# A change to a kernel

A Trainium2 kernel in Tile. Each change is traced through the code before it is run; then its result is given, and at the end why.

## The inputs

From the reference program:

~~~python
D_MODEL = 2048
BATCH = 1
SEQ = 256
DEPTH = 1
BRANCH_WIDTH = 1024
N_BRANCH = 3
GLA_HEADS = 4
GLA_DK = 128
GLA_DV = 256
GLA_RANK = 16
GLA_TAU = 16.0
GLA_CHUNK = 64
SWA_Q_HEADS = 16
SWA_KV_HEADS = 2
SWA_HEAD_DIM = 64
SWA_WINDOW = 128
MOBA_HEADS = 8
MOBA_HEAD_DIM = 128
MOBA_BLOCK = 256
MOBA_TOPK = 3
MOBA_Q_CHUNK = 16
DEEPNORM_ALPHA = (2 * DEPTH) ** 0.25
DEEPNORM_BETA = (8 * DEPTH) ** -0.25
LN_EPS = 1e-5
RMS_EPS = 1e-6
IN_SPLITS = (
    GLA_HEADS * GLA_DK, GLA_HEADS * GLA_DK, GLA_HEADS * GLA_DV, GLA_RANK, BRANCH_WIDTH,
    SWA_Q_HEADS * SWA_HEAD_DIM, SWA_KV_HEADS * SWA_HEAD_DIM, SWA_KV_HEADS * SWA_HEAD_DIM, BRANCH_WIDTH,
    MOBA_HEADS * MOBA_HEAD_DIM, MOBA_HEADS * MOBA_HEAD_DIM, MOBA_HEADS * MOBA_HEAD_DIM, BRANCH_WIDTH,
    N_BRANCH * D_MODEL,
)
VALUE_SEGMENTS = (2, 7, 11)
D_IN = sum(IN_SPLITS)
_first_inputs = first_inputs
_narrow_inputs = first_inputs
MIX_WIDTH = D_MODEL
CONV_CH = MIX_WIDTH // 2
CONV_GROUPS = 8
CHUNK = 64
def setup_inputs(seed=0):
    out = dict(first_inputs(seed))
    for name, value in second_inputs(seed + 1).items():
        if name != "x":
            out[name + "_2"] = value
    for name, value in third_inputs(seed + 2).items():
        if name != "x":
            out[name + "_3"] = value
    return out
def setup_inputs(seed=0):
    import zlib
    import numpy as np
    out = dict(_drawn_inputs(seed))
    spreads = {}
    factors = {'swa_sinks': 3.647, 'b_i_3': 6.288}
    for name, (base, spread) in spreads.items():
        noise = np.random.default_rng([zlib.crc32(name.encode()), seed]).standard_normal(out[name].shape)
        drawn = base * np.exp(spread * noise) if base else spread * noise
        out[name] = __import__('jax').numpy.asarray(drawn.astype(out[name].dtype))
    for name, factor in factors.items():
        out[name] = (out[name] * factor).astype(out[name].dtype)
    return out
~~~

## The kernel

This version passes the check below. Parts that the changes do not touch are left out, as marked.

~~~python
import math
from contextlib import ExitStack
import numpy as np
import concourse.bass as bass
import concourse.tile as tile
from concourse import mybir
F32 = mybir.dt.float32
F32R = mybir.dt.float32r
I32 = mybir.dt.int32
AF = mybir.ActivationFunctionType
ALU = mybir.AluOpType
AX = mybir.AxisListType
D = 2048
T = 256
KT = 16
# ... lines 16 to 18 left out
def _units(w):
    K, C = w.shape
    v = w.reshape(K // 256, 2, 128, C // 512, 512).transpose(3, 0, 2, 1, 4)
    return v.reshape(-1, 128, 1024)
def _units_n(w, n):
    K, C = w.shape
    kk = 1024 // n
    v = w.reshape(K // (128 * kk), kk, 128, n).transpose(0, 2, 1, 3)
    return v.reshape(-1, 128, 1024)
def _narrow(w, n=32):
    K, c = w.shape
    o = np.zeros((128, K // 128, n), np.float32)
    o[:, :, :c] = w.reshape(K // 128, 128, c).transpose(1, 0, 2)
    return o.reshape(128, -1)
# ... lines 33 to 38 left out
    return np.take(w, order, axis=axis).reshape(s)
def _constants():
    i = np.arange(128)
    f = []
    f.append(np.eye(128))
    tri = (i[:, None] <= i[None, :]).astype(np.float32)
    f.append(tri)
    f.append(tri / 16.0)
    cm = np.where(i[None, :] <= i[:, None], 0.0, NEG)
    up = np.where(i[None, :] > i[:, None], 0.0, NEG)
    f.append(np.concatenate([cm, np.zeros((128, 128)), cm], 1))
# ... lines 50 to 56 stand in the diff
        seg = i // (2 * hs)
        first = (i % (2 * hs)) < hs
        m.append((seg[:, None] == seg[None, :]) & first[:, None] & ~first[None, :])
    m.append(np.eye(128, dtype=bool))
    return cf, np.concatenate(m, 1).astype(np.int32)
ORDER2 = (("c", 0), ("c", 1), ("q", 0), ("q", 1), ("z", 0), ("z", 1))
NARROW2 = 8 * sum({"c": 2, "q": 3, "z": 1}[kind] for kind, c in ORDER2[:ORDER2.index(("q", 0)) + 1])
# ... lines 64 to 72 left out
CF, CI = _constants()
CF_IDENT, CF_TRI, CF_TRIG, CF_CAUS, CF_SWA, CF_MISC = 0, 128, 256, 384, 768, 1152
def pack(inp):
# ... lines 76 to 78 left out
    a["x_t"] = np.ascontiguousarray(x.reshape(T, KT, 128).transpose(2, 1, 0)).reshape(128, KT * T)
    a["x"] = x.reshape(2, 128, D)
    a["cf"] = CF
# ... lines 82 to 87 left out
    u = [_units(aq), _units(ak), _units(av), _units(_pair_heads(bq, 1)),
         _units_n(np.concatenate([bk, bv], 1), 256),
         _units(cq), _units(ck), _units(cv), _units(ag), _units(_pair_heads(bg, 1)), _units(cg)]
    for m in range(4):
        for n in range(3):
            u.append(_units(mg[:, n * D + m * 512: n * D + m * 512 + 512]))
            u.append(_units(wb[n][:, m * 512:(m + 1) * 512]))
# ... lines 95 to 102 stand in the diff
                              _cols(g["ln_g"][0]), _cols(g["ln_b"][0])], 1)
    a["sinks"] = g["swa_sinks"]
    a["ln_r"] = np.concatenate([g["ln_g"], g["ln_b"]], 0)
    w = g["w_in_2"][0]
    cval, cgate, qw, kw, vw, zw = [w[:, i * 1024:(i + 1) * 1024] for i in range(6)]
    of = {"c": (cgate, cval), "q": (qw, kw, vw), "z": (zw,)}
    u = [_units(m[:, c * 512:c * 512 + 512]) for kind, c in ORDER2 for m in of[kind]]
    wo = g["w_out_2"][0]
    u += [_units(wo[:1024, :1536]), _units(wo[1024:, :1536]), _units(wo[:, 1536:])]
    wgu, wd = g["w_gate_up_2"][0], g["w_down_2"][0]
    for kind, f in _ffn_order(SUPER2):
        if kind == "up":
            u += [_units(wgu[:, f * 512:f * 512 + 512]), _units(wgu[:, 5632 + f * 512:5632 + f * 512 + 512])]
        else:
            u.append(_units(wd[SUPER2[f][0] * 512:(SUPER2[f][-1] + 1) * 512]))
    a["w2"] = np.concatenate(u, 0)
    a["w2n"] = _narrow(w[:, 6144:6160])
    dw = g["conv_dw_w_2"][0]
    gw = g["gdn_conv_w_2"][0]
    a["v2"] = np.concatenate([dw.reshape(31, 8, 128).transpose(2, 1, 0).reshape(128, 248),
                              gw.reshape(4, 24, 128).transpose(2, 1, 0).reshape(128, 96),
                              _cols(g["conv_dw_b_2"][0]), _cols(g["conv_ln_g_2"][0]), _cols(g["conv_ln_b_2"][0]),
                              _cols(g["gdn_norm_w_2"][0]), _cols(g["ln1_g_2"][0]), _cols(g["ln1_b_2"][0]),
                              _cols(g["ln2_g_2"][0]), _cols(g["ln2_b_2"][0])], 1)
    a["gdn_s"] = np.concatenate([g["gdn_A_log_2"], g["gdn_dt_bias_2"]], 1)
    a["ln1_r_2"] = np.concatenate([g["ln1_g_2"], g["ln1_b_2"]], 0)
    a["ln2_r_2"] = np.concatenate([g["ln2_g_2"], g["ln2_b_2"]], 0)
# ... lines 130 to 136 stand in the diff
    u += [_units(wo[:1536, :1536]), _units(wo[1536:, :1536]), _units(wo[:, 1536:])]
    wu, wd = g["w_up_3"][0], g["w_down_3"][0]
    for kind, f in _ffn_order(SUPER3):
        if kind == "up":
            u.append(_units(wu[:, f * 512:f * 512 + 512]))
# ... lines 142 to 148 stand in the diff
    a["bif"] = np.concatenate([g["b_i_3"], g["b_f_3"]], 1)
    a["lam"] = np.concatenate([g["lam_q1_3"], g["lam_k1_3"], g["lam_q2_3"], g["lam_k2_3"]], 1)
    i = np.arange(128, dtype=np.float32)
    d = i[:, None] - i[None, :]
    a["dist"] = np.concatenate([d, d + 128, d], 1)
    a["ln1_r_3"] = np.concatenate([g["ln1_g_3"], g["ln1_b_3"]], 0)
    a["ln2_r_3"] = np.concatenate([g["ln2_g_3"], g["ln2_b_3"]], 0)
# ... lines 156 to 179 left out
class Event(Side):
    def __init__(self):
        super().__init__(None, 0.0)
    def set(self, at):
        self.done, self.ready = True, at
FUNC_SET = {AF.Exp: 0, AF.Ln: 1, AF.Sigmoid: 2, AF.Silu: 3, AF.Sqrt: 4}
class Builder:
    RAW, HL, AHEAD, WINDOW = 5, 4, 3, 4
# ... lines 188 to 194 stand in the diff
    NSPLIT = (1, 1, 2, 2, 2, 2, 2, 2, 2)
    HOP, LAG, FILL, BANKS = 0.3, 3.0, 2.0, 4
    def __init__(self, ctx, tc, ap):
        self.tc, self.ap = tc, ap
        self.nc = Engines(self, tc.nc)
        self.clk = {"P": 0.0, "V": 0.0, "A": 0.0, "G": 0.0}
# ... lines 201 to 212 left out
        self.units, self.i_dma, self.i_split, self.i_use = [], 0, 0, 0
        self.live, self.hl, self.used = {}, {}, {}
    def account(self, key, op, a, k):
        out = a[0] if a else k["out"]
        n = out.free_size()
        ins = [x for x in list(a[1:]) + [k.get("in_"), k.get("in0"), k.get("in1"), k.get("in_values")] if isinstance(x, bass.AP)]
# ... lines 219 to 229 left out
        elif key == "A":
            c = (0.05 if psum else 0.093) + 0.000834 * n + 0.09 * sum(isinstance(k.get(i), bass.AP) for i in ("bias", "scale"))
            if k.get("accum_out") is not None:
                c += 0.093
            fn = FUNC_SET.get(a[2]) if op == "activation" else None
# ... lines 235 to 242 left out
        else:
            c = 0.1 + 0.0022 * n + (0.4 if k.get("op") == ALU.pow else 0.0)
# ... lines 245 to 251 left out
        self.clk[key] = max(self.clk[key], ready) + c
        if s is not None:
            s.ready = self.clk[key] + self.HOP
    def can(self, s):
        e, now = s.next, self.clk["P"]
# ... lines 257 to 259 left out
        if e == "F":
            return max(s.ready if s.key != "V" else 0.0, self.clk["V"]) <= now + self.FILL
        if e == "*":
            return s.ready <= now + 0.3 and min(self.clk["A"], self.clk["V"]) <= min(now + lag, self.hold)
        return (s.ready <= now + 0.3 or s.key == e) and self.clk[e] <= min(now + lag, self.hold)
    def free_bank(self):
        return sum(s.holds for s in self.urgent + self.sides) < self.BANKS
    def advance(self, s):
        self.pick = "V" if s.next in ("V", "F") or (s.next == "*" and self.clk["V"] < self.clk["A"]) else "A"
        self.cur, before = s, self.cur
# ... lines 270 to 296 left out
    def tick(self):
        while True:
            moved = False
            for s in self.active():
                self.start(s)
                if not s.done and not s.blocked() and s.next is not None and self.can(s):
                    self.advance(s)
                    moved = True
            self.sweep()
            if not moved:
                return
    def wait(self, *sides):
        while not all(s.done for s in sides):
            self.tick()
# ... lines 311 to 316 left out
            best = min(act, key=lambda s: max(s.ready, self.clk["P" if s.next == "P" else "A" if s.next in "A*" else
                                                                 "G" if s.next == "G" else "V"]))
            if best.next == "P":
                self.clk["P"] = max(self.clk["P"], best.ready)
            self.advance(best)
            self.sweep()
    def _add(self, q, gen):
        s = Side(gen, self.clk["P"] + self.HOP)
# ... lines 325 to 332 left out
    def copy(self, out, in_, scale=None):
        if self.pick == "V":
            if scale is None:
                self.nc.vector.tensor_copy(out, in_)
            else:
                self.nc.vector.tensor_scalar(out, in_, scale, None, op0=ALU.mult)
        elif scale is None:
            self.nc.scalar.copy(out, in_)
        else:
            self.nc.scalar.activation(out, in_, AF.Copy, scale=scale)
# ... lines 343 to 351 left out
    def const(self, shape, dt=F32, tag=None):
        n = self.name("cst")
        return self.pc.tile(shape, dt, name=n, tag=tag or n)
    def bank(self):
        return self.pm.tile([128, 512], F32, name=self.name("mb"), tag="mb")
# ... lines 357 to 359 left out
    def prefetch(self, upto):
        while self.i_dma < upto:
            src, n = self.units[self.i_dma]
# ... lines 363 to 366 left out
    def get(self, more=True):
        u = self.i_use
        self.i_use += 1
        if more:
            self.ahead(u, u + self.AHEAD + 1)
        hi, lo, at = self.hl.pop(u)
        self.clk["P"] = max(self.clk["P"], at)
        return hi, lo, u
    def ahead(self, u, upto):
        nc, N = self.nc, len(self.units)
        self.prefetch(min(N, self.i_split + self.RAW))
        while self.i_split < min(N, upto) and not (
                self.slow and self.i_split > u or self.press and self.urgent and self.i_split > u + self.NEAR):
            t, n = self.live.pop(self.i_split)
# ... lines 381 to 389 stand in the diff
        self.base = 0.0
    def done_with(self, u):
        self.used[u] = self.clk["P"]
    def gemm_b(self, x, evict, nk=KT, cols=512, k0=0):
# ... lines 394 to 402 stand in the diff
            hi, lo, u = self.get()
            for kk in range(per):
                xh, xl = x(k0 + k)
                i = 0
# ... lines 407 to 414 stand in the diff
                            self.tick()
# ... lines 416 to 421 stand in the diff
        self.base = 0.0
        self.tick()
    def gemm_a(self, x, evict, nk=KT, k0=0, tail=0):
        banks = [[self.bank()], [self.bank() for _ in range(2 if tail else 1)]]
        n = nk // 2
        def part(i, hl, kk, tb, half=None):
            k = 2 * i + kk
            xh, xl = x(k0 + k)
            ts = slice(tb * 128, tb * 128 + 128)
            w = 512 // len(banks[tb])
            for j in range(len(banks[tb])) if half is None else (half,):
                c = kk * 512 + j * w
                for t, (xt, wt) in enumerate(((xh, hl[0]), (xh, hl[1]), (xl, hl[0]))):
                    self.nc.tensor.matmul(banks[tb][j][:, 0:w], xt[:, ts], wt[:, c:c + w], start=(k == 0 and t == 0),
                                          stop=(k == nk - 1 and t == 2), skip_group_check=True)
                self.tick()
        for i in range(n - tail):
            hl = self.get()
# ... lines 440 to 442 left out
            self.done_with(hl[2])
        if tail:
            u = self.i_use
            self.ahead(u + tail, u + tail)
            hls = [self.get(more=False) for i in range(tail)]
# ... lines 448 to 450 left out
            self.hold = self.clk["P"] + tail * 6 * 0.215 - self.HOLD
            self.evict(evict, banks[0][0], 0)
            last = self.LAST
            for i in range(tail):
                for kk in range(2):
                    part(n - tail + i, hls[i], kk, 1, None if i < tail - last else 0)
                if i < tail - last:
                    self.done_with(hls[i][2])
                    if i < tail - self.LATE:
                        self.ahead(hls[i][2] + self.HL, hls[i][2] + self.HL + 1)
            self.evict(evict, banks[1][0], 1, 0)
            for i in range(tail - last, tail):
                for kk in range(2):
                    part(n - tail + i, hls[i], kk, 1, 1)
                self.done_with(hls[i][2])
            self.hold = math.inf
            self.evict(evict, banks[1][1], 1, 256)
        else:
            self.evict(evict, banks[0][0], 0)
            self.evict(evict, banks[1][0], 1)
    def split_pages(self, n):
        return [(self.page([128, 4, 256], F32R), self.page([128, 4, 256], F32R)) for _ in range(n)]
# ... lines 473 to 475 left out
    def split(self, hi, lo, src):
        self.nc.scalar.copy(hi, src)
        self.nc.vector.tensor_tensor(lo, src, hi, op=ALU.subtract)
    class Norm:
        def __init__(self, B, h):
            self.B, self.h = B, h
            self.st = B.const([128, 2, 8, 6], tag="st")
            self.mv, self.rs, self.nm = B.small([128, 2, 2]), B.small([128, 2]), B.small([128, 2])
            self.mean, self.scale = [Event(), Event()], [Event(), Event()]
        def load(self, rows):
            B = self.B
            self.gb = [[B.page([128, 1024]) for _ in range(2)] for _ in range(2)]
            for i in range(2):
                for hf in range(2):
                    B.nc.sync.dma_start(self.gb[i][hf],
                                        rows[i:i + 1, hf * 1024:hf * 1024 + 1024].to_broadcast([128, 1024]))
        def stats(self, s, i, tb, last):
# ... lines 493 to 495 left out
            if last:
                nc.vector.bn_aggr(self.mv[:, tb, :], self.st[:, tb, :, :])
                self.mean[tb].set(B.clk["V"])
                B.base = B.clk["V"]
                B.rsqrt(self.rs[:, tb:tb + 1], self.mv[:, tb, 1:2], 1.0, 1e-5)
                self.scale[tb].set(B.clk["G"] + B.HOP)
# ... lines 502 to 504 left out
        def apply(self, tb, c0, n):
            nc = self.B.nc
            i, s = c0 // 1024, slice(c0 % 1024, c0 % 1024 + n)
# ... lines 508 to 510 left out
            nc.vector.scalar_tensor_tensor(z, z, self.mv[:, tb, 0:1], g, op0=ALU.subtract, op1=ALU.mult)
# ... lines 512 to 527 left out
    def ln_split(self, ln, gcol, bcol):
        nc, h = self.nc, ln.h
        pages = self.split_pages(4)
        of, first, sides = [None] * KT, 0, []
        moved = [Event(), Event()]
        self.press = True
        def shift(tb):
# ... lines 535 to 537 left out
            moved[tb].set(self.cur.ready)
        def scaled(tb, k0, n):
            z = h[tb][k0 // 8][:, k0 % 8 * 128:(k0 % 8 + n) * 128]
            if tb and k0 < self.ZV:
                yield ln.scale[tb]
                yield "V"
                nc.vector.tensor_scalar(z, z, ln.mv[:, tb, 0:1], ln.rs[:, tb:tb + 1], op0=ALU.subtract, op1=ALU.mult)
# ... lines 545 to 548 left out
        def tiles(k0, n):
# ... lines 550 to 555 left out
            for j in range(n):
                for tb in range(2):
                    c = (k0 % 8 + j) * 128
                    nc.tensor.transpose(b[:, j * 256 + tb * 128: j * 256 + tb * 128 + 128],
                                        h[tb][i][:, c:c + 128], self.ident)
            hi, lo = pages[k0 // 4]
            f = self.page([128, n, 256])
            yield "A"
            for j in range(n):
                k = k0 + j
                nc.scalar.activation(hi[:, k % 4, :], b[:, j * 256:j * 256 + 256], AF.Identity, bias=bcol[:, k:k + 1],
# ... lines 567 to 572 left out
            q = slice(k0 % 4, k0 % 4 + n)
            nc.vector.tensor_tensor(lo[:, q, :], f, hi[:, q, :], op=ALU.subtract)
        zs = [[None] * KT, [None] * KT]
# ... lines 576 to 589 left out
        at = self.kt_of(pages)
        def x(k):
            if not of[k].done:
                self.wait(of[k])
            if k == KT - 1:
                self.press = False
            self.clk["P"] = max(self.clk["P"], of[k].ready)
            return at(k)
        return x, sides
    def ln_residual(self, h, rows, sides):
        nc = self.nc
        for half in range(2):
            gb = [self.page([128, 1024]) for _ in range(2)]
            for i in range(2):
                nc.sync.dma_start(gb[i], rows[i:i + 1, half * 1024:half * 1024 + 1024].to_broadcast([128, 1024]))
# ... lines 605 to 607 left out
            self.cur.ready, self.cur.key = max(self.cur.ready, self.clk["P"] + 8.0), None
            for tb in range(2):
                for q in range(2):
                    s = slice(q * 512, q * 512 + 512)
                    yield "F"
                    nc.vector.tensor_tensor(h[tb][half][:, s], h[tb][half][:, s], gb[0][:, s], op=ALU.mult)
# ... lines 614 to 623 stand in the diff
        return t
    def setup(self):
        cf = self.load("cf", list(CF.shape))
        ci = self.load("ci", list(CI.shape), I32)
        self.ident = cf[:, CF_IDENT:CF_IDENT + 128]
        self.tri = cf[:, CF_TRI:CF_TRI + 128]
        self.trig = cf[:, CF_TRIG:CF_TRIG + 128]
        self.m_caus = cf[:, CF_CAUS:CF_CAUS + 384]
        self.m_swa = cf[:, CF_SWA:CF_SWA + 384]
# ... lines 633 to 638 stand in the diff
        f = [self.page([128, 4, 256]) for _ in range(4)]
        for c in range(4):
            self.nc.sync.dma_start(f[c], self.ap["x_t"][:, c * 1024:(c + 1) * 1024].rearrange("p (k t) -> p k t", t=256))
            if c == 0:
                self.prefetch(1)
        self.prefetch(3)
        at, done = self.kt_of(pages), [0]
        self.slow = True
        def x(k):
            while done[0] < min(8, k // 2 + 2):
                c, q = divmod(done[0], 2)
                s = slice(q * 2, q * 2 + 2)
                self.split(pages[c][0][:, s, :], pages[c][1][:, s, :], f[c][:, s, :])
                done[0] += 1
            if self.slow and done[0] == 8:
                self.slow = False
                self.ahead(self.i_use, self.i_use + 2)
            return at(k)
        return x
    def load_h(self):
        h = [[self.page([128, 1024]) for _ in range(2)] for _ in range(2)]
        for tb in range(2):
# ... lines 661 to 663 left out
    def soft_rows(self, S, bias, sink=None, norm=True, P=None):
# ... lines 665 to 669 left out
        for tb, q in enumerate((slice(0, 128), slice(128, 384))):
# ... lines 671 to 696 left out
    def transpose_p(self, P):
        b = self.side_bank()
        for i in range(3):
            self.nc.tensor.transpose(b[:, i * 128:i * 128 + 128], P[:, i * 128:i * 128 + 128], self.ident)
        return b
    def pv(self, o, v0, v1, PT):
        nc = self.nc
        nc.tensor.matmul(o, v0, PT[:, 0:256], start=True, stop=False, skip_group_check=True)
        nc.tensor.matmul(o[:, 128:256], v1, PT[:, 256:384], start=False, stop=True, skip_group_check=True)
    def turn(self, P):
# ... lines 707 to 709 left out
        self.copy(P, b[:, 0:384])
    def attention(self, qT, kT, v0, v1, bias, out):
# ... lines 712 to 716 left out
        yield "P"
        O = self.side_bank()
        self.pv(O[:, 0:256], v0, v1, P)
        yield "*"
        self.copy(out, O[:, 0:256])
# ... lines 722 to 728 stand in the diff
        ln_g, ln_b = v1[:, 50:66], v1[:, 66:82]
# ... lines 730 to 742 stand in the diff
                b = self.side_bank()
                nc.tensor.matmul(b, alrT[:, tb * 128:tb * 128 + 128], wup, start=True, stop=True)
                yield "V"
                l = g[:, tb, :]
                nc.vector.tensor_tensor(l, b, glab, op=ALU.add)
# ... lines 748 to 753 left out
                nc.vector.scalar_tensor_tensor(l, l, 0.0, e, op0=ALU.min, op1=ALU.subtract)
        s_pre = self.add(gla_pre())
        def copy_out(dst, scale):
            def ev(b):
                for i in range(2):
                    d = dst[:, 2 * i:2 * i + 2, :]
                    s = b[i].rearrange("p (a t) -> p a t", t=256)
                    if scale is None:
                        nc.scalar.copy(d, s)
# ... lines 763 to 765 left out
        def copy_v(dst, c):
            return lambda b, tb: nc.scalar.copy(dst[tb][:, c * 512:c * 512 + 512], b)
        self.gemm_b(x, copy_out(aq, 128 ** -0.5))
        self.gemm_b(x, copy_out(ak, None))
        for c in range(2):
            self.gemm_a(x, copy_v(av, c))
        def gla_head(h, out):
# ... lines 773 to 782 left out
            nc.scalar.copy(bT, b[:, 0:256])
            at = self.scr([128, 384])
            nc.gpsimd.memset(at[:, 0:256], 0.0)
            for l, hs in enumerate(LEVELS + (0,)):
                if hs:
# ... lines 788 to 791 left out
                    nc.vector.tensor_tensor(v(E), bv, bv[:, :, hs - 1:hs].to_broadcast([128, n, 2 * hs]),
                                            op=ALU.subtract)
# ... lines 794 to 804 left out
                for tb in range(2):
                    s = slice(tb * 128, tb * 128 + 128)
                    nc.tensor.matmul(b[:, s], lhs[:, s], rhs[:, s], start=True, stop=True)
                yield "V"
                nc.vector.copy_predicated(at[:, 0:256].rearrange("p (a t) -> p a t", t=128),
# ... lines 810 to 821 left out
            self.copy(at[:, 256:384], b[:, 0:128])
            yield "P"
            o = self.side_bank()
            vs = slice(h * 256, h * 256 + 256)
            nc.tensor.matmul(o[:, 0:256], at[:, 0:128], av[0][:, vs], start=True, stop=True)
            nc.tensor.matmul(o[:, 256:512], at[:, 256:384], av[0][:, vs], start=True, stop=False)
            nc.tensor.matmul(o[:, 256:512], at[:, 128:256], av[1][:, vs], start=False, stop=True)
# ... lines 829 to 840 left out
            for hf in range(2):
                for tb in range(2):
                    nc.tensor.transpose(b[:, hf * 256 + tb * 128:hf * 256 + tb * 128 + 128],
                                        ot[tb][:, hf * 128:hf * 128 + 128], self.ident)
            yield "*"
            for hf in range(2):
                self.copy(out[:, hf, :], b[:, hf * 256:hf * 256 + 256], norm_g[:, hf:hf + 1])
        ya = [self.page([128, 4, 256]) for _ in range(2)]
        s_gla = [self.add(gla_head(h, ya[h // 2][:, (h % 2) * 2:(h % 2) * 2 + 2, :])) for h in range(4)]
        bq = [self.page([128, 4, 256]) for _ in range(2)]
        bkv = self.page([128, 2, 256])
        bv = self.page([128, 2, 128])
        for c in range(2):
            self.gemm_b(x, copy_out(bq[c], 64 ** -0.5))
        def ev_kv(b):
            nc.scalar.copy(bkv, b[0].rearrange("p (a t) -> p a t", t=256))
        self.gemm_b(x, ev_kv, cols=256)
        def swa_v():
            yield "P"
            b = self.side_bank()
            for tb in range(2):
                nc.tensor.transpose(b[:, tb * 128:tb * 128 + 128], bkv[:, 1, tb * 128:tb * 128 + 128], self.ident)
            yield "*"
            self.copy(bv, b[:, 0:256].rearrange("p (a t) -> p a t", t=128))
        s_v = self.add(swa_v())
        def swa_pair(j, out):
            PT = []
            for r in range(2):
                rows = slice(r * 64, r * 64 + 64)
                yield "P"
                S = self.side_bank()
                self.qk(S, bq[j // 4][rows, j % 4, :], bkv[rows, 0, :])
# ... lines 873 to 879 left out
            for r in range(2):
                rows = slice(r * 64, r * 64 + 64)
                self.pv(O[rows, 0:256], bv[:, 0, rows], bv[:, 1, rows], PT[r])
            yield "*"
            self.copy(out, O[:, 0:256])
        yb = [self.page([128, 4, 256]) for _ in range(2)]
        s_swa = [self.add(swa_pair(j, yb[j // 4][:, j % 4, :])) for j in range(8)]
        cq = [self.page([128, 4, 256]) for _ in range(2)]
        ck = [self.page([128, 4, 256]) for _ in range(2)]
        cv = [self.page([128, 1024]) for _ in range(2)]
        for c in range(2):
            self.gemm_b(x, copy_out(cq[c], 128 ** -0.5))
        for c in range(2):
            self.gemm_b(x, copy_out(ck[c], None))
        for c in range(2):
            self.gemm_a(x, copy_v(cv, c))
        yc = [self.page([128, 4, 256]) for _ in range(2)]
        s_mob = []
        for h in range(8):
            vs = slice(h * 128, h * 128 + 128)
# ... lines 900 to 902 left out
        def ev_gate(raw, pages):
            def ev(b):
                hi, lo = pages
                s = self.page([128, 4, 256])
                for i in range(2):
                    q = slice(2 * i, 2 * i + 2)
                    nc.scalar.activation(s[:, q, :], b[i].rearrange("p (a t) -> p a t", t=256), AF.Silu)
                for i in range(2):
                    q = slice(2 * i, 2 * i + 2)
                    nc.vector.tensor_tensor(s[:, q, :], s[:, q, :], raw[:, q, :], op=ALU.mult)
                    self.split(hi[:, q, :], lo[:, q, :], s[:, q, :])
            return ev
        for raws, need in ((ya, s_gla), (yb, s_swa), (yc, s_mob)):
            for c in range(2):
# ... lines 917 to 921 left out
                self.gemm_b(x, ev)
# ... lines 923 to 925 left out
        for m in range(4):
            acc = self.page([128, 4, 256])
            pages = self.split_pages(1)[0]
            for n in range(3):
                gate = self.page([128, 4, 256])
                def ev_m(b, n=n, m=m, gate=gate):
                    for cb in range(4):
                        c = n * 16 + m * 4 + cb
                        nc.scalar.activation(gate[:, cb, :], b[cb // 2][:, (cb % 2) * 256:(cb % 2) * 256 + 256],
                                             AF.Sigmoid, bias=b_merge[:, c:c + 1])
                self.gemm_b(x, ev_m)
                def ev_u(b, n=n, gate=gate, acc=acc, pages=pages):
                    for i in range(2):
                        q = slice(2 * i, 2 * i + 2)
# ... lines 940 to 947 left out
                self.gemm_b(y, ev_u, nk=8, k0=n * 8)
# ... lines 949 to 956 left out
    def copy_out(self, dst, scale):
        def ev(b):
            for i in range(2):
                d = dst[:, 2 * i:2 * i + 2, :]
                s = b[i].rearrange("p (a t) -> p a t", t=256)
                if scale is None:
                    self.nc.scalar.copy(d, s)
# ... lines 964 to 966 left out
    def conv4(self, dst, wcol, c0):
        nc = self.nc
        def gen(b):
            for t in range(4):
                yield "V" if t else "A"
                for cb in range(4):
                    p = b[cb // 2][:, (cb % 2) * 256:(cb % 2) * 256 + 256 - t]
                    w = wcol[:, (c0 + cb) * 4 + 3 - t:(c0 + cb) * 4 + 4 - t]
                    d = dst[:, cb, t:]
# ... lines 976 to 982 left out
    def ev_h(self, h, c, first, ln=None):
        nc = self.nc
        def ev(b, tb, c0=None):
            c1, w = c % 2 * 512 + (c0 or 0), 512 if c0 is None else 256
            s = h[tb][c // 2][:, c1:c1 + w]
# ... lines 988 to 996 left out
    def block2(self, h, x, res, store):
        nc, ap = self.nc, self.ap
        v2 = self.load("v2", list(ap["v2"].shape), tag="w")
# ... lines 1000 to 1005 left out
        gs = self.load("gdn_s", [128, 16], src=ap["gdn_s"].to_broadcast([128, 16]), tag="c3")
        ident, tri = self.ident, self.tri
        ch = [self.page([128, 4, 256]) for _ in range(2)]
        ca = [self.page([128, 4, 256]) for _ in range(2)]
# ... lines 1010 to 1023 left out
        def conv_norm(waits):
# ... lines 1025 to 1030 left out
            for k in range(8):
# ... lines 1032 to 1034 left out
                nc.vector.tensor_tensor(a, a, b[:, 0:256], op=ALU.subtract)
# ... lines 1036 to 1050 left out
            for c in range(2):
                for q in range(4):
# ... lines 1053 to 1058 left out
                    if q % 2:
                        s = slice(q - 1, q + 1)
                        nc.scalar.copy(cy[c][0][:, s, :], ca[c][:, s, :])
                        yield "V"
                        nc.vector.tensor_tensor(cy[c][1][:, s, :], ca[c][:, s, :], cy[c][0][:, s, :], op=ALU.subtract)
        s_conv = []
        def conv(c):
# ... lines 1066 to 1069 left out
            def ev_c(b):
                for i in range(2):
                    q = slice(2 * i, 2 * i + 2)
                    nc.vector.tensor_tensor(ch[c][:, q, :], ch[c][:, q, :],
                                            b[i].rearrange("p (a t) -> p a t", t=256), op=ALU.mult)
            self.gemm_b(x, ev_g)
            self.gemm_b(x, ev_c)
            s_conv.append(self.add_fill(taps(c)))
            if len(s_conv) == 2:
# ... lines 1079 to 1091 stand in the diff
            a, e, na = self.small([128, 2, 8]), self.small([128, 2, 8]), self.small([128, 8])
            nc.scalar.activation(na, gs[:, 0:8], AF.Exp)
            yield "V"
            nc.vector.tensor_tensor(a, bt[:, :, 8:16], gs[:, 8:16].unsqueeze(1).to_broadcast([128, 2, 8]), op=ALU.add)
            yield "A"
# ... lines 1097 to 1105 left out
            for tb in range(2):
                nc.tensor.matmul(b[:, tb * 8:tb * 8 + 8], tri, a[:, tb, :], start=True, stop=True)
                nc.tensor.matmul(b[:, 16 + tb * 8:24 + tb * 8], self.ones, a[:, tb, :], start=True, stop=True)
            yield "A"
            nc.scalar.copy(gc, b[:, 0:16].rearrange("p (a c) -> p a c", c=8))
            nc.scalar.copy(gl, b[:, 16:32].rearrange("p (a c) -> p a c", c=8))
            nc.scalar.activation(eg, gc, AF.Exp)
            yield "V"
            nc.vector.tensor_tensor(kd, gl, gc, op=ALU.subtract)
            yield "A"
            nc.scalar.activation(kd, kd, AF.Exp)
        def norms(c, q, k, waits):
            for s in waits:
                yield s
            hs = slice(c * 4, c * 4 + 4)
            ss = self.const([128, 2, 2, 4], tag="c6")
# ... lines 1122 to 1128 left out
            for i in range(2):
                for tb in range(2):
                    for j in range(4):
                        nc.tensor.matmul(b[:, (i * 2 + tb) * 4 + j:(i * 2 + tb) * 4 + j + 1],
                                         sq[i][:, j, tb * 128:tb * 128 + 128], self.ones[:, 0:1], start=True, stop=True)
            yield "V"
            nc.vector.tensor_scalar(ss, b[:, 0:16].rearrange("p (i a c) -> p i a c", i=2, a=2), 1e-6, None, op0=ALU.add)
            rk = self.const([128, 2, 4], tag="c7")
# ... lines 1137 to 1142 left out
            nc.vector.scalar_tensor_tensor(rowv[:, :, hs], rowv[:, :, hs], -0.5, gc[:, :, hs], op0=ALU.mult,
                                           op1=ALU.subtract)
# ... lines 1145 to 1148 left out
        def head(hd, qT, kT, vT, out):
            tbs = [slice(0, 128), slice(128, 256)]
# ... lines 1151 to 1157 left out
            for tb in range(2):
                nc.tensor.matmul(b[:, tbs[tb]], cl(rowv, tb).to_broadcast([128, 128]), ident, start=True, stop=True)
            for tb in range(2):
                nc.tensor.transpose(b[:, 256 + tb * 128:384 + tb * 128], vT[:, tbs[tb]], ident)
# ... lines 1162 to 1178 left out
            nc.scalar.copy(two(U), ident.unsqueeze(1).to_broadcast([128, 2, 128]))
            yield "P"
            b = self.side_bank()
            for tb in range(2):
                nc.tensor.transpose(b[:, tbs[tb]], N[:, tbs[tb]], ident)
                nc.tensor.transpose(b[:, 256 + tb * 128:384 + tb * 128], E[:, tbs[tb]], ident)
# ... lines 1185 to 1188 left out
            nc.scalar.copy(AT, b[:, 256:512])
            for l in range(5, -1, -1):
                yield "P"
                b = self.side_bank()
                for tb in range(2):
                    nc.tensor.matmul(b[:, tbs[tb]], N[:, tbs[tb]], U[:, tbs[tb]], start=True, stop=True)
                    nc.tensor.transpose(b[:, 256 + tb * 128:384 + tb * 128], U[:, tbs[tb]], ident)
                yield "A"
                nc.scalar.copy(WX.rearrange("p a t -> p (a t)"), b)
# ... lines 1198 to 1201 left out
                if l < self.BLOCKS:
                    yield "A"
                    hs = LEVELS[l]
                    for r in range(0, 128, 2 * hs):
                        nc.scalar.copy(two(U)[r:r + hs, :, r + hs:r + 2 * hs],
# ... lines 1207 to 1213 left out
            nc.tensor.transpose(b[:, 128:256], kT[:, 0:128], ident)
            yield "A"
            nc.scalar.copy(vk[:, 0:128], b[:, 0:128])
# ... lines 1217 to 1223 left out
            nc.scalar.copy(S1, b[:, 0:128])
            nc.scalar.copy(oo[:, 0:128], b[:, 128:256])
# ... lines 1226 to 1237 left out
            nc.scalar.copy(vn, b[:, 0:128])
# ... lines 1239 to 1258 left out
            for tb in range(2):
                nc.tensor.transpose(b[:, tbs[tb]], oo[:, tbs[tb]], ident)
            yield "A"
            nc.scalar.activation(out, b[:, 0:256], AF.Copy, scale=nw)
        yr = [self.page([128, 4, 256]) for _ in range(2)]
        s_head, s_g = [], []
        def qkv(c):
            qkv = [self.page([128, 4, 256]) for _ in range(3)]
            s_cv = []
            for i in range(3):
# ... lines 1269 to 1275 stand in the diff
                def hd(j=j):
                    yield s_n
                    yield from head(c * 4 + j, qkv[0][:, j, :], qkv[1][:, j, :], qkv[2][:, j, :], yr[c][:, j, :])
                s_head.append(self.add(hd()))
        zs = [self.page([128, 4, 256]) for _ in range(2)]
        def gate(c):
# ... lines 1282 to 1284 left out
            self.gemm_b(x, ev_z)
# ... lines 1286 to 1288 left out
        def gated(c, i):
# ... lines 1290 to 1292 left out
            q = slice(2 * i, 2 * i + 2)
            nc.vector.tensor_tensor(zs[c][:, q, :], zs[c][:, q, :], yr[c][:, q, :], op=ALU.mult)
            yield "A"
            nc.scalar.copy(gy[c][0][:, q, :], zs[c][:, q, :])
            yield "V"
            nc.vector.tensor_tensor(gy[c][1][:, q, :], zs[c][:, q, :], gy[c][0][:, q, :], op=ALU.subtract)
# ... lines 1299 to 1302 left out
        for c in range(3):
            self.gemm_a(self.kt_of(cy), self.ev_h(h, c, True), nk=8)
        self.wait(*s_gy)
        ln = self.Norm(self, h)
        for c in range(3):
            self.gemm_a(self.kt_of(gy), self.ev_h(h, c, False, ln), nk=8)
# ... lines 1309 to 1316 left out
        def act_up(g_, pages):
            def ev(b):
                for i in range(2):
                    q = slice(2 * i, 2 * i + 2)
# ... lines 1321 to 1323 left out
        def up(f):
            g_ = self.page([128, 4, 256])
            pages = self.split_pages(1)[0]
            self.gemm_b(x2, act_gate(g_))
            self.gemm_b(x2, act_up(g_, pages))
            return pages
        def end(ln):
            if store:
                ln.load(ap["ln2_r_2"])
# ... lines 1333 to 1336 left out
    def ffn(self, sup, up, h, res, end):
        ln = self.Norm(self, h)
        hid = {}
        for kind, f in _ffn_order(sup):
# ... lines 1341 to 1343 left out
            else:
# ... lines 1345 to 1348 left out
                for c in range(4):
                    if last and c == 3:
                        x = end(ln)
                    self.gemm_a(self.kt_of(pages), self.ev_h(h, c, f == 0, ln if last else None), nk=4 * len(pages),
                                tail=self.last(c) if last else 0)
        return x
    def block3(self, h, x, res):
        nc, ap = self.nc, self.ap
        v3 = self.load("v3", list(ap["v3"].shape), tag="v")
# ... lines 1358 to 1363 left out
        bif = self.load("bif", [128, 12], src=ap["bif"].to_broadcast([128, 12]), tag="c3")
        lamv = self.load("lam", [128, 256], src=ap["lam"].to_broadcast([128, 256]), tag="c1")
        dist = self.load("dist", [128, 384], tag="c2")
        ident = self.ident
        seg = (slice(0, 128), slice(128, 384))
        tbs = (slice(0, 128), slice(128, 256))
        ys = self.split_pages
        y = [None] * 4
        def ykt(k):
            if y[k // 4] is None:
                y[k // 4] = ys(1)[0]
            return y[k // 4][0][:, k % 4, :], y[k // 4][1][:, k % 4, :]
# ... lines 1376 to 1386 stand in the diff
            for tb in range(2):
                nc.tensor.transpose(b[:, tb * 32:tb * 32 + 32], nT[:, tbs[tb]], ident[0:32, 0:32])
            yield "A"
            nc.scalar.copy(nt, b[:, 0:64].rearrange("p (a c) -> p a c", c=32))
# ... lines 1391 to 1396 stand in the diff
                yield "P"
                S = self.side_bank()
                self.qk(S, qi[rows, hd // 2, :], ki[rows, :])
                yield "A"
                r = self.scr([128, 384])
# ... lines 1402 to 1409 left out
            for _ in range(8):
# ... lines 1411 to 1417 left out
            nc.vector.tensor_scalar(sel, idx, -2e38, 1.0, op0=ALU.is_le, op1=ALU.subtract)
            nc.vector.scalar_tensor_tensor(sel, sel, -NEG, self.m_caus, op0=ALU.mult, op1=ALU.add)
        s_idx = self.add(index())
        F_ = self.const([128, 2, 6])
        rr = self.const([128, 2, 6])
        def mgates():
# ... lines 1424 to 1434 left out
            nc.vector.scalar_tensor_tensor(a, a, 0.0, e, op0=ALU.min, op1=ALU.subtract)
# ... lines 1436 to 1439 left out
            nc.tensor.matmul(b[:, 6:12], self.ones, a[:, 0, :], start=False, stop=True)
            yield "A"
            nc.scalar.copy(F_, b[:, 0:12].rearrange("p (a c) -> p a c", c=6))
            yield "V"
            nc.vector.tensor_tensor(rr, li, F_, op=ALU.subtract)
# ... lines 1445 to 1490 left out
        vp = [self.page([128, 2, 512]) for _ in range(3)]
# ... lines 1492 to 1494 left out
        def copy_vp(c):
            return lambda b, tb: nc.scalar.copy(vp[c][:, tb, :], b)
        qkm = [self.page([128, 4, 256]) for _ in range(3)]
        s_cv = []
        for c in range(3):
            gen = self.conv4(qkm[c], mw, c * 4)
            self.gemm_b(x, lambda b, gen=gen: s_cv.append(self.add_urgent(gen(b))))
        for c in range(3):
            self.gemm_a(x, copy_vp(c))
        mr = [self.page([128, 4, 256]) for _ in range(2)]
        def mhead(hd):
# ... lines 1506 to 1511 left out
            for tb in range(2):
                nc.tensor.matmul(b[:, 128 + tb * 128:256 + tb * 128], rr[:, tb, hd:hd + 1].to_broadcast([128, 128]), ident,
# ... lines 1514 to 1531 left out
            nc.vector.tensor_tensor(sm[:, 4, :], sm[:, 4, :], F_[:, :, hd], op=ALU.subtract)
# ... lines 1533 to 1546 left out
            for tb in range(2):
                nc.tensor.transpose(b[:, tbs[tb]], on[:, tbs[tb]], ident)
            yield "*"
            self.copy(mr[hd // 4][:, hd % 4, :], b[:, 0:256], mg[:, hd:hd + 1])
        s_m = [self.add(mhead(i)) for i in range(6)]
        qka = [self.page([128, 4, 256]) for _ in range(3)]
        def ev_qk(c):
            def ev(b):
                for i in range(2):
# ... lines 1556 to 1558 left out
                    else:
                        nc.scalar.copy(d, s)
            return ev
        for c in range(3):
            self.gemm_b(x, ev_qk(c))
# ... lines 1564 to 1610 left out
        def chead(hd):
            slope = 2.0 ** (-8.0 * (hd + 1) / 4)
            Ps = []
            for m in range(2):
                rows = slice(m * 64, m * 64 + 64)
# ... lines 1616 to 1645 left out
        def ev_o(c):
            def ev(b):
                self.wait(*s_m)
                for i in range(len(b)):
# ... lines 1650 to 1653 left out
                    for j in range(2):
                        hi, lo = ykt(6 + k + j)
# ... lines 1656 to 1658 left out
        self.gemm_b(x, ev_o(1), cols=256)
# ... lines 1660 to 1723 left out
~~~

## The check

Each version is built for the chip and then run in the instruction-level simulator with its race detector on. The run must end, and the outputs must be finite and agree with the reference within bounds. A version can fail by a data race, a semaphore race, a deadlock, NaN or inf, wrong values, a read of memory that it has not written, or a refusal by the build. The simulator fills memory that was never written with NaN and refuses most reads of bytes that still belong to an earlier tile. Tile gives a tile its slot at its first write; tiles of one tag take their slots in the order in which the code first writes them, while other ready work may be reordered; a deadlock over slots is found when the kernel is built.

## Change 1, to the kernel above

~~~diff
--- before.py
+++ after.py
@@ -50,7 +50,7 @@
     f.append(np.concatenate([cm, up, cm], 1))
     f.append(np.concatenate([np.full((128, 1), 0.0), np.full((128, 1), -0.5),
                              np.full((128, 1), 1.0), np.zeros((128, 1)),
-                             np.ones((128, 128)), np.full((128, 128), 1.0 / 1024)], 1))
+                             np.ones((128, 128)), np.full((128, 128), 1.0 / 1024), np.tile(np.eye(32), (4, 1))], 1))
     cf = np.concatenate(f, 1).astype(np.float32)
     m = []
     for hs in LEVELS:
@@ -95,8 +95,8 @@
     u.append(_units(g["w_o"][0]))
     a["w1"] = np.concatenate(u, 0)
     a["w1n"] = _narrow(alr)
-    wu = np.zeros((32, 512), np.float32)
-    wu[:16] = g["gla_w_up"][0]
+    wu = np.zeros((64, 512), np.float32)
+    wu[:16] = wu[32:48] = g["gla_w_up"][0]
     a["gla_w"] = wu
     a["gla_b"] = g["gla_b"]
     a["v1"] = np.concatenate([_cols(g["gla_norm_g"][0]), _cols(g["b_merge"][0].reshape(-1)),
@@ -130,7 +130,7 @@
     w = g["w_in_3"][0]
     sp = np.cumsum([0, 768, 768, 768, 512, 64, 8, 768, 768, 768, 768, 6, 6, 512, 512, 512])
     (qa, ka, va, qi, ki, wi, qm, km, vm, om, im, fm, qc, kc, vc) = [w[:, sp[i]:sp[i + 1]] for i in range(15)]
-    u = [_units(qi), _units_n(np.concatenate([ki, ki], 1), 128), _units(np.concatenate([qm, km], 1)),
+    u = [_units(qi), _units_n(np.concatenate([wi, im, fm, np.zeros((D, 44), np.float32), ki], 1), 128), _units(np.concatenate([qm, km], 1)),
          _units(np.concatenate([va, vm], 1)), _units(np.concatenate([qa, ka], 1)), _units(qc), _units(kc), _units(vc),
          _units(om[:, :512]), _units_n(om[:, 512:], 256)]
     wo = g["w_out_3"][0]
@@ -142,7 +142,6 @@
         else:
             u.append(_units(wd[SUPER3[f][0] * 512:(SUPER3[f][-1] + 1) * 512]))
     a["w3"] = np.concatenate(u, 0)
-    a["w3n"] = _narrow(np.concatenate([wi, im, fm], 1))
     a["v3"] = np.concatenate([g["conv_m_3"][0].reshape(4, 12, 128).transpose(2, 1, 0).reshape(128, 48),
                               _cols(g["m_norm_g_3"][0]), _cols(g["c_norm_g_3"][0]),
                               _cols(g["ln1_g_3"][0]), _cols(g["ln1_b_3"][0])], 1)
@@ -188,7 +187,7 @@
     LAST = 1
     PLAG, BLOCKS = 1.0, 3
     LATE, NEAR = 2, 1
-    ZV, HOLD = 4, 0.5
+    ZV, HOLD = 8, 0.5
     Z0 = ((0, 4), (4, 4), (8, 4), (12, 4))
     Z1 = ((0, 1), (1, 1), (2, 2), (4, 4), (8, 4), (12, 4))
     TAIL, PAGES, SCR = 4, 30, 8
@@ -381,9 +380,14 @@
             hi = self.phl.tile([128, 1024], F32R, name=self.name("hi"), tag="hi")
             lo = self.phl.tile([128, 1024], F32R, name=self.name("lo"), tag="lo")
             self.base = self.used.pop(self.i_split - self.HL, 0.0)
-            nc.scalar.copy(hi[:, :n], t[:, :n])
+            if n == 1024:
+                h, l, s = hi, lo, t
+            else:
+                v = hi.rearrange("p (k c) -> p k c", c=64)
+                h, l, s = v[:, :, 0:32], v[:, :, 32:64], t[:, :n].rearrange("p (k c) -> p k c", c=32)
+            nc.scalar.copy(h, s)
             self.base = max(self.base, self.clk["A"])
-            nc.vector.tensor_tensor(lo[:, :n], t[:, :n], hi[:, :n], op=ALU.subtract)
+            nc.vector.tensor_tensor(l, s, h, op=ALU.subtract)
             self.hl[self.i_split] = (hi, lo, self.clk["V"] + self.HOP)
             self.i_split += 1
             self.prefetch(min(N, self.i_split + self.RAW))
@@ -394,9 +398,7 @@
         nc = self.nc
         nb = (cols + 255) // 256
         banks = [self.bank() for _ in range(nb)]
-        per = 1024 // max(cols, 32) if cols != 32 else nk
-        nblk = max(1, cols // 128)
-        M = min(cols, 128)
+        per, nblk = 1024 // cols, cols // 128
         k = 0
         while k < nk:
             x(k0 + k)
@@ -407,8 +409,8 @@
                 for t, (wt, xt) in enumerate(((hi, xh), (lo, xh), (hi, xl))):
                     for cb in range(nblk):
                         c = kk * cols + cb * 128
-                        o = banks[cb // 2][:M, (cb % 2) * 256:(cb % 2) * 256 + 256]
-                        nc.tensor.matmul(o, wt[:, c:c + M], xt, start=(k == 0 and t == 0 and cb % 2 == 0),
+                        o = banks[cb // 2][:, (cb % 2) * 256:(cb % 2) * 256 + 256]
+                        nc.tensor.matmul(o, wt[:, c:c + 128], xt, start=(k == 0 and t == 0 and cb % 2 == 0),
                                          stop=(k == nk - 1 and t == 2), skip_group_check=True)
                         i += 1
                         if i % 3 == 0 or i == 3 * nblk:
@@ -416,6 +418,20 @@
                 k += 1
             self.done_with(u)
         self.evict(evict, banks)
+    def gemm_n(self, x, evict):
+        bank = self.bank()
+        x(0)
+        w, _, u = self.get()
+        for k in range(KT):
+            xh, xl = x(k)
+            c = k * 64
+            self.nc.tensor.matmul(bank[0:64, 0:256], w[:, c:c + 64], xh, start=(k == 0), stop=(k == KT - 1),
+                                  skip_group_check=True)
+            self.nc.tensor.matmul(bank[0:32, 0:256], w[:, c:c + 32], xl, start=False, stop=(k == KT - 1),
+                                  skip_group_check=True)
+            self.tick()
+        self.done_with(u)
+        self.evict(evict, bank)
     def evict(self, ev, *banks):
         self.base = self.clk["P"] + self.HOP
         ev(*banks)
@@ -614,10 +630,11 @@
                     yield "F"
                     nc.vector.tensor_tensor(h[tb][half][:, s], h[tb][half][:, s], gb[1][:, s], op=ALU.add)
     def plan(self, b):
-        w, n = self.ap[f"w{b}"], (self.ap[f"w{b}n"], 512)
+        w = self.ap[f"w{b}"]
         u = [(w[i], 1024) for i in range(w.shape[0])]
-        at = {1: 0, 2: NARROW2, 3: 10}[b]
-        self.units += u[:at] + [n] + u[at:]
+        if b < 3:
+            u.insert((0, NARROW2)[b - 1], (self.ap[f"w{b}n"], 512))
+        self.units += u
     def load(self, name, shape, dt=F32, src=None, tag=None):
         t = self.const(shape, dt, tag)
         self.nc.sync.dma_start(t, self.ap[name] if src is None else src)
@@ -633,6 +650,7 @@
         self.mhalf = cf[:, CF_MISC + 1:CF_MISC + 2]
         self.ones = cf[:, CF_MISC + 4:CF_MISC + 132]
         self.mean1k = cf[:, CF_MISC + 132:CF_MISC + 260]
+        self.fold = cf[0:64, CF_MISC + 260:CF_MISC + 292]
         self.lev = [ci[:, l * 128:l * 128 + 128] for l in range(8)]
     def load_x(self):
         pages = self.split_pages(4)
@@ -722,7 +740,7 @@
     def block1(self):
         nc, ap = self.nc, self.ap
         x = self.load_x()
-        wup = self.load("gla_w", [32, 512], tag="c1")
+        wup = self.load("gla_w", [64, 512], tag="c1")
         self.setup()
         v1 = self.load("v1", list(ap["v1"].shape), tag="v")
         norm_g, b_merge = v1[:, 0:2], v1[:, 2:50]
@@ -730,13 +748,13 @@
         glab = self.load("gla_b", [128, 512], src=ap["gla_b"].to_broadcast([128, 512]), tag="c2")
         sink = self.load("sinks", [128, 16], src=ap["sinks"].to_broadcast([128, 16]), tag="c3")
         self.prefetch(self.RAW)
-        alrT = self.const([32, 256], tag="c4")
+        alrT = self.const([64, 256], tag="c4")
         g = self.page([128, 2, 512])
         aq, ak = self.page([128, 4, 256]), self.page([128, 4, 256])
         av = [self.page([128, 1024]) for _ in range(2)]
         def ev_alr(b):
-            nc.scalar.copy(alrT, b[0][0:32, 0:256])
-        self.gemm_b(x, ev_alr, cols=32)
+            nc.scalar.copy(alrT, b[0:64, 0:256])
+        self.gemm_n(x, ev_alr)
         def gla_pre():
             for tb in range(2):
                 yield "P"
@@ -1079,13 +1097,14 @@
                 s_conv.append(self.add_urgent(conv_norm(s_conv[:2])))
         col = self.const([128, 8, 2, 8], tag="c5")
         beta, gc, rowv, nbr, nbre, kd, eg, sc = [col[:, i] for i in range(8)]
-        baT = self.const([32, 256], tag="c4")
+        baT = self.const([64, 256], tag="c4")
         gl = self.const([128, 2, 8])
         def gates():
             yield "P"
             b = self.side_bank()
             for tb in range(2):
-                nc.tensor.transpose(b[:, tb * 32:tb * 32 + 32], baT[:, tb * 128:tb * 128 + 128], ident[0:32, 0:32])
+                nc.tensor.matmul(b[:, tb * 32:tb * 32 + 32], baT[:, tb * 128:tb * 128 + 128], self.fold, start=True,
+                                 stop=True)
             yield "A"
             bt = b[:, 0:64].rearrange("p (a c) -> p a c", c=32)
             nc.scalar.activation(beta, bt[:, :, 0:8], AF.Sigmoid)
@@ -1269,7 +1288,7 @@
                 gen = self.conv4(qkv[i], gw, i * 8 + c * 4)
                 self.gemm_b(x, lambda b, gen=gen: s_cv.append(self.add_urgent(gen(b))))
             if c == 0:
-                self.gemm_b(x, lambda b: nc.scalar.copy(baT, b[0][0:32, 0:256]), cols=32)
+                self.gemm_n(x, lambda b: nc.scalar.copy(baT, b[0:64, 0:256]))
                 s_g.append(self.add_urgent(gates()))
             s_n = self.add_urgent(norms(c, qkv[0], qkv[1], s_cv + s_g))
             for j in range(4):
@@ -1376,11 +1395,16 @@
         qi = self.page([128, 4, 256])
         kd = self.page([128, 512])
         ki, nT = kd[:, 0:256], kd[0:32, 256:512]
+        k_there = Event()
         nt = self.const([128, 2, 32], tag="c5")
         sel = self.const([128, 384], tag="c4")
         self.gemm_b(x, self.copy_out(qi, None))
-        self.gemm_b(x, lambda b: nc.scalar.copy(ki, b[0][:, 0:256]), cols=128)
-        self.gemm_b(x, lambda b: nc.scalar.copy(nT, b[0][0:32, 0:256]), cols=32)
+        def ev_k(b):
+            nc.scalar.copy(ki[64:128, :], b[0][64:128, 0:256])
+            nc.scalar.copy(nT, b[0][0:32, 0:256])
+            nc.scalar.dma_start(ki[0:64, :], ki[64:128, :])
+            k_there.set(self.clk["A"] + 4.0)
+        self.gemm_b(x, ev_k, cols=128)
         def narrow():
             yield "P"
             b = self.side_bank()
@@ -1391,6 +1415,7 @@
         s_nt = self.add_urgent(narrow())
         def index():
             yield s_nt
+            yield k_there
             idx = self.const([128, 384])
             for hd in range(8):
                 rows = slice((hd % 2) * 64, (hd % 2) * 64 + 64)
~~~

### Trace

1. The hunks, in order.
- `_constants`: 32 columns of `np.tile(np.eye(32), (4, 1))` at the end of `cf`.
- `pack`: `gla_w` becomes [64, 512] with the weights also in rows 32..47. In `w3`, `[ki, ki]` becomes `[wi, im, fm, zeros 44, ki]`, and `w3n` goes.
- `ZV` 4 to 8.
- `ahead`: for n = 512, hi and lo interleave inside one tile of tag "hi", and tile `lo` stays unwritten.
- `gemm_b`: the `cols=32` forms go. `gemm_n` is added and uses one "mb" bank, partitions 0..63.
- `plan`: no narrow unit for block 3.
- `setup`: `self.fold`.
- Block 1: `wup` (c1) and `alrT` (c4) have 64 rows.
- Block 2: `baT` (c4) has 64 rows, and a transpose becomes a matmul with `fold`.
- Block 3: `ev_k` copies two row ranges and issues a DMA from ACT. Event `k_there` gates `index`.

2. Constants. The misc part has 4 + 128 + 128 = 260 columns before the new ones, so `CF_MISC + 260:CF_MISC + 292` is exactly the new block. `load("cf", list(CF.shape))` follows the width, now 1444. Rows 0..63 are two stacked 32×32 identities. Growth is 128 bytes per partition. The changed tiles of tags c1 and c4 keep their free widths (512 and 256), because only rows grow. The SBUF total cannot be formed, and the growth is small.

3. The unit order. Block 3 formerly held 8 units of `qi`, 2 of `ki`, then the narrow one at 10. The new 128-wide matrix still gives 2048/(128·8) = 2 units: 8 + 6 + 6 + 44 + 64 = 128 columns. `u` then goes on with `qm, km`. The calls are `qi`, the `cols=128` one, and afterwards the remaining ones, with one narrow `gemm_b` gone. Block 1 inserts at 0. Block 2 inserts at `NARROW2` = 8·(2+2+3) = 56, after c0, c1 and q0, where `qkv(0)` calls `gemm_n`. `"w3n"` is no longer asked for in `plan`, since `b < 3` guards it. Consumption and supply agree.

4. The split for n = 512. `v` views `hi` as 16 groups of 64. ACT writes columns 0..31 of each group and VectorE writes 32..63 with s − h. The source is `t[:, :512]` in 16 groups of 32, which is the `_narrow` layout (k·32 + c). Group 0 fills 0..63, group 7 fills 448..511, and group 15 fills 960..1023, so all 1024 columns are written. Is the VectorE write into the tile it also reads a hazard? Its read columns and write columns are disjoint, and Tile orders the subtract after the copy it reads. For n = 1024 the whole tiles are the same ranges as before.

5. Does the unwritten `lo` hurt? A slot is given at the first write and this tile has none. `gemm_n` takes `w, _, u`, so nothing reads it either. No slot is held and no NaN is read. Later `lo` tiles are written in code order as before.

6. `gemm_n` accumulation, k = 0: `start=True` on partitions 0..63, columns 0..255, with M = 64. Rows 0..31 get hi·xh and rows 32..63 get lo·xh. The next matmul has `w[:, 0:32]`, xl and `start=False`. The Trainium skill's PSUM page says that a matmul without `first_mm` adds where the bit is set. The first matmul set the bits on these columns in quadrants 0 and 1, so rows 0..31 gain hi·xl. At k = 7, c = 448 covers group 7. At k = 15, c = 960 and the slice ends at 1024. Both matmuls carry `stop` at k = 15, so the second adds after a `stop`. The same skill page says that `last_mm` behaves as no flag, and `skip_group_check=True` is set. The three products match the old three. The bank is that call's own tile, so no other group clears its bits. `x(0)` precedes `get`, and `x(k)` splits the activations before each use.

7. Eviction. `evict` calls `ev(bank)`, so `b[0:64, 0:256]` indexes the tile itself, and both narrow callers dropped `[0]`. All 64 rows were written. The ACT read of PSUM and write of SBUF at partition 0 is legal.

8. The users of the folded rows. In block 1 the matmul contracts 64 rows: rows 0..15 and 32..47 meet the same weights, giving (hi·xh + hi·xl) + lo·xh. Rows 16..31 and 48..63 are finite zeros against zeros. In block 2 `baT[:, 0:128]` against `fold` gives column j = row j + row j + 32, shape [128, 32]. The second matmul (tb = 1) writes columns 32..63 with `start=True`. That clears bits, not the first's data, and neither accumulates further. `bt` reads columns 0..63, all written. K = 64 for both operands, starting at partition 0.

9. Remaining forms of `gemm_b`. cols 512 gives per 2, nblk 4. cols 256 gives 4 and 2. cols 128 gives 8 and 1. The old formulas give the same, with M = 128 in each. The printed calls leave no `cols=32`.

10. Block 3 outputs. Bank rows 0..7 are wi, 8..13 im, 14..19 fm, 20..63 zero and 64..127 k. `nT` takes rows 0..31 in the old narrow order, so `nt` keeps its columns. `ki[64:128]` takes rows 64..127 at the same partitions.

11. Who writes `ki[0:64]`? Formerly the duplicate columns did; now `nc.scalar.dma_start(ki[0:64, :], ki[64:128, :])` does. It moves 64 rows of 256 fp32 within SBUF, same dtype, with the partitions on dim 0, so HWDGE may carry it. Can the DMA read before the ACT copy lands, being on the same queue? Queue order would not suffice, but Tile tracks the RAW dependency and generates the semaphore. Likewise `qk` on `ki[0:64]` depends on the DMA write, and Tile waits on its completion. `nT` lies in columns 256..511, outside the DMA's range.

12. Can `k_there` block for ever? `ev_k` runs inside the `gemm_b` call, before `s_idx = self.add(index())`, so it is already done with ready = ACT clock + 4.0. `index` yields two sides in succession, as `for s in waits: yield s` does in `norms`. The event only steers emission order; the data order is Tile's. Whether an ACT `dma_start` is accounted stands in left-out lines. The printed ones need only `a[0].free_size()`, and `a[2]` is read only for `activation`.

13. `ZV = 8`. With tb = 1, `Z1`'s group (4, 4) now takes the VectorE form (z − mean)·rs. It yields `ln.scale[1]` first, and `stats` sets that after writing `rs`. The other form stands in left-out lines. The printed form is the full normalisation that groups k0 = 0, 1, 2 already receive, and slice `z` is 512 columns of half 0.

14. Weighing. No certain fault follows. The riskiest new access is `index` reading `ki[0:64]` after the SBUF to SBUF DMA. It is closed by the `dma_start` written under the same tile `kd`, whose RAW edges Tile waits on. What remains is the unwritten `lo` tile and the second add after `stop` in `gemm_n`. The version is expected to pass.

Verdict before the run: it passes the check (chance of passing: 86 in 100).

### Result

The version passed the check.

## Why change 1 passed

A near version failed with a data race:

~~~text
PsumBankConflict: PSUM bank conflict (core 0): PE WRITE(sb1606_12636) and the earlier PE WRITE(sb1606_12636) both use PSUM bank 7, partitions 0-31, and nothing orders them: the earlier instruction is PE instruction #8776 and engine PE is only synchronized with PE instructions through #8772. PSUM collision: two Tensor Engine matmuls from different row tiles (stationary operands at SBUF partitions 0 and 32, tiling mode 32x128) write the same PSUM bank quadrant (partitions 0-127 and 0-127) without ordering. The PE array runs different row tiles of one tiling mode concurrently; on trn2 this is NRT error 1004 (PSUM_COLLISION) at 4 or more fp32 columns per matmul and silently wrong sums at 1-2 col [cut]
~~~

From that version to this one:

~~~diff
--- before.py
+++ after.py
@@ -51,5 +51,5 @@
     f.append(np.concatenate([np.full((128, 1), 0.0), np.full((128, 1), -0.5),
                              np.full((128, 1), 1.0), np.zeros((128, 1)),
-                             np.ones((128, 128)), np.full((128, 128), 1.0 / 1024)], 1))
+                             np.ones((128, 128)), np.full((128, 128), 1.0 / 1024), np.tile(np.eye(32), (4, 1))], 1))
     cf = np.concatenate(f, 1).astype(np.float32)
     m = []
@@ -651,4 +651,5 @@
         self.ones = cf[:, CF_MISC + 4:CF_MISC + 132]
         self.mean1k = cf[:, CF_MISC + 132:CF_MISC + 260]
+        self.fold = cf[0:64, CF_MISC + 260:CF_MISC + 292]
         self.lev = [ci[:, l * 128:l * 128 + 128] for l in range(8)]
     def load_x(self):
@@ -1103,8 +1104,6 @@
             b = self.side_bank()
             for tb in range(2):
-                for r in (0, 32):
-                    rows = slice(r, r + 32)
-                    nc.tensor.matmul(b[:, tb * 32:tb * 32 + 32], baT[rows, tb * 128:tb * 128 + 128], ident[rows, rows],
-                                     start=(r == 0), stop=(r == 32))
+                nc.tensor.matmul(b[:, tb * 32:tb * 32 + 32], baT[:, tb * 128:tb * 128 + 128], self.fold, start=True,
+                                 stop=True)
             yield "A"
             bt = b[:, 0:64].rearrange("p (a c) -> p a c", c=32)
~~~

The easiest break was in `gates()`. `gemm_n` leaves `baT` with hi·xh + hi·xl in rows 0..31 and lo·xh in rows 32..63, and these must be summed.

The near version summed them with two accumulating matmuls, `baT[rows, ...]` for r = 0 and 32, into the same `b` columns. Its message names stationary operands at SBUF partitions 0 and 32, tiling mode 32x128, writing one bank quadrant unordered. That fits this loop. The exact pair of iterations is not named, so assigning the message to one `tb` is only likely.

The rule is in the message and on the Trainium skill's PSUM page: different row tiles may not write one PSUM bank at the same time, and PE queue order does not prevent it.

Here one matmul per `tb` contracts all 64 rows against `self.fold`, two stacked 32×32 identities. Both `tb` matmuls start at partition 0 with K = 64, so they share one row tile, and the sum over the halves happens inside the array. The kernel before the change was safe for the same reason: its transposes all read `baT` at partition 0.

In `gemm_n` both matmuls contract all 128 partitions, so they too have one row tile, and the second adds where the first set the bits.

On a chip. No chip run of this version is shown, and a pass in the simulator leaves that open.

The trace in hindsight. The forecast was right. Step 8 decided it: it records that K = 64 starts at partition 0 and that `fold` sums rows j and j + 32. It never states the row-tile rule, so the real hazard was closed by fact rather than by name; step 14 instead ranks the `ki[0:64]` DMA as riskiest. The recount agrees: `CF` is 1412 + 32 = 1444 columns, `NARROW2` is 56, and `ki` takes 2 units. The result settles, in the simulator, the unwritten `lo` tile, the add after `stop`, and `k_there`. Steps 12 and 13 rested partly on left-out lines (`account`, the other form in `scaled`).

To carry over. When partial sums stacked at different partitions are combined by matmul, check whether separate matmuls with stationary operands in different row tiles write the same PSUM bank, or whether one matmul contracts all rows.
